# A change to a kernel

A Trainium2 kernel in Tile for eight cores. Each change is traced through the code before it is run; then its result is given, and at the end why.

## The inputs

From the reference program:

~~~python
D_MODEL = 1024
BATCH = 1
SEQ = 512
DEPTH = 1
D_MIX = D_MODEL
SSM_WIDTH = D_MIX // 4
POOL_WIDTH = D_MIX // 4
ATT_WIDTH = D_MIX // 2
N_PROJ = SSM_WIDTH + POOL_WIDTH + 3 * ATT_WIDTH
SSM_GROUP = 16
SSM_GROUPS = SSM_WIDTH // SSM_GROUP
SSM_STATE = 64
SSM_DT_MIN = 1e-3
SSM_DT_MAX = 1e-1
POOL_WINDOWS = (2, 4, 8, 16)
POOL_GROUP = POOL_WIDTH // len(POOL_WINDOWS)
ATT_HEAD_DIM = 64
ATT_HEADS = ATT_WIDTH // ATT_HEAD_DIM
MOBA_BLOCK = 256
MOBA_TOPK = 3
MOBA_Q_CHUNK = 32
REL_BUCKETS = 32
REL_MAX_DIST = 128
MOE_GROUPS = 4
MOE_EXPERTS_PER_GROUP = 4
MOE_EXPERTS = MOE_GROUPS * MOE_EXPERTS_PER_GROUP
MOE_TOPK = 2
D_EXPERT = D_MODEL // 4
RMS_EPS = 1e-6
NEG_INF = -1e30
kernel_name = 'hybrid_s5_pool_moba_hmoe'
~~~

The reference program's inputs, by name, type and shape, before any split over the cores:

~~~text
x: bfloat16 [1, 512, 1024]
rel_bias: bfloat16 [32, 8]
norm1_g: bfloat16 [1, 1024]
w_in: bfloat16 [1, 1024, 2048]
ssm_a_re: bfloat16 [1, 16, 64]
ssm_a_im: bfloat16 [1, 16, 64]
ssm_log_dt: bfloat16 [1, 16]
ssm_b_re: bfloat16 [1, 16, 64, 16]
ssm_b_im: bfloat16 [1, 16, 64, 16]
ssm_c_re: bfloat16 [1, 16, 16, 64]
ssm_c_im: bfloat16 [1, 16, 16, 64]
ssm_d: bfloat16 [1, 256]
ssm_glu_w: bfloat16 [1, 256, 256]
ssm_glu_b: bfloat16 [1, 256]
pool_w: bfloat16 [1, 4, 64, 64]
pool_b: bfloat16 [1, 256]
pool_scale: bfloat16 [1, 256]
w_out: bfloat16 [1, 1024, 1024]
norm2_g: bfloat16 [1, 1024]
moe_group_w: bfloat16 [1, 1024, 4]
moe_group_b: bfloat16 [1, 4]
moe_router_w: bfloat16 [1, 4, 1024, 4]
moe_router_b: bfloat16 [1, 4, 4]
moe_w_gate: bfloat16 [1, 16, 1024, 256]
moe_w_up: bfloat16 [1, 16, 1024, 256]
moe_w_down: bfloat16 [1, 16, 256, 1024]
final_norm_g: bfloat16 [1024]
~~~

## The kernel

This version passes the check below.

~~~python
import ml_dtypes
import numpy as np
import concourse.bass as bass
from concourse import mybir
ET = mybir.EngineType
F32 = mybir.dt.float32
F32R = mybir.dt.float32r
BF = mybir.dt.bfloat16
FP = mybir.dt.float16
A = mybir.AluOpType
AF = mybir.ActivationFunctionType
AX = mybir.AxisListType
CORES = ("core_a", "core_b", "hbm")
GROUPS = [list(range(8))]
SEQ, D = 512, 1024
ROUND = 12582912.0
NEG = -1e30
def input_shard_spec():
    return {
        "rel_bias": (None, CORES),
        "ssm_a_re": (None, CORES, None),
        "ssm_a_im": (None, CORES, None),
        "ssm_log_dt": (None, CORES),
        "ssm_b_re": (None, CORES, None, None),
        "ssm_b_im": (None, CORES, None, None),
        "ssm_c_re": (None, CORES, None, None),
        "ssm_c_im": (None, CORES, None, None),
        "ssm_d": (None, CORES),
        "moe_w_gate": (None, CORES, None, None),
        "moe_w_up": (None, CORES, None, None),
        "moe_w_down": (None, CORES, None, None),
    }
def _t5_bucket(n):
    n = np.maximum(n, 0)
    nf = np.maximum(n, 1).astype(np.float32)
    large = 16 + (np.log(nf / np.float32(16)) / np.float32(np.log(8.0)) * np.float32(16)).astype(np.int32)
    return np.where(n < 16, n, np.minimum(large, 31))
def _constants():
    ident = np.eye(128, dtype=np.float32)
    n = 511 - np.arange(640)
    onehot = np.zeros((33, 640), np.float32)
    onehot[_t5_bucket(n), np.arange(640)] = (n >= 0)
    onehot[32] = (n < 0)
    band = np.zeros((8, 128, 3, 128), np.float32)
    ti = np.arange(128)[:, None]
    to = np.arange(128)[None, :]
    for c in range(8):
        win = 2 ** (1 + c // 2)
        lagd = to - ti
        band[c, :, 0] = ((lagd >= 0) & (lagd < win)) / np.minimum(to + 1, win) - (lagd == 0)
        band[c, :, 1] = ((lagd >= 0) & (lagd < win)) / win - (lagd == 0)
        band[c, :, 2] = ((lagd + 128) < win) / win
    misc = np.zeros((128, 384), np.float32)
    misc[:, 0:128] = 1000.0 + np.arange(128) % 32
    p = np.arange(128)
    misc[:64, 128:256] = np.arange(64)[:, None] < (p % 64)[None, :]
    misc[:, 256:384] = (p % 64)[:, None] == (p % 64)[None, :]
    bf = ml_dtypes.bfloat16
    return dict(ident=ident, identb=ident.astype(bf), onehot=onehot.astype(bf), band=band.reshape(1024, 384), misc=misc,
                tidx=np.arange(SEQ, dtype=np.float32)[None])
def kernel(tc, ins, outs):
    nc = tc.nc
    V, S, T, G, Y = nc.vector, nc.scalar, nc.tensor, nc.gpsimd, nc.sync
    K = {k: nc.inline_tensor(v, name="cst_" + k) for k, v in _constants().items()}
    with tc.sbuf_pool(name="sb", bufs=1) as P, tc.psum_pool(name="ps", bufs=8) as PS, \
            tc.tile_pool(name="dr", bufs=1, space=bass.MemoryType.DRAM) as DR, \
            tc.manual_schedule(engines={ET.PE, ET.DVE, ET.Activation, ET.Pool}):
        def sb(shape, dt, name, tag=None):
            return P.tile(shape, dt, name=name, tag=tag or name)
        def ps(shape=(128, 512), dt=F32, name="bank"):
            return PS.tile(list(shape), dt, name=name, tag="bank")
        x_t = [sb([128, D], BF, f"x{i}") for i in range(4)]
        xr = ins["x"][0].rearrange("(i p) d -> i p d", p=128)
        w_in = sb([128, 8, 256], BF, "w_in")
        wsrc = ins["w_in"][0].rearrange("(c p) n -> p c n", p=128)
        ident = sb([128, 128], F32, "ident")
        g1r = sb([8, 128], BF, "g1r")
        wz = sb([128, 512], BF, "wz")
        V.memset(wz[:], 0.0)
        pid = Y.partition_id()
        rb = sb([32, 1], BF, "rb")
        onehot = sb([33, 640], BF, "onehot")
        identb = sb([128, 128], BF, "identb")
        S.dma_start(out=identb[:], in_=K["identb"][:])
        S.dma_start(out=g1r[:], in_=ins["norm1_g"][0].rearrange("(c p) -> c p", c=8))
        S.dma_start(out=x_t[1][:], in_=xr[1])
        Y.dma_start(out=x_t[0][:], in_=xr[0])
        pid = Y.partition_id()
        rb = sb([32, 1], BF, "rb")
        onehot = sb([33, 640], BF, "onehot")
        Y.dma_start(out=w_in[:, :, 0:64], in_=wsrc[:, :, bass.ds(pid * 64 + 512, 64)])
        Y.dma_start(out=w_in[:, :, 64:96], in_=wsrc[:, :, bass.ds(pid * 32, 32)])
        Y.dma_start(out=w_in[:, :, 96:128], in_=wsrc[:, :, bass.ds(pid * 32 + 256, 32)])
        Y.dma_start(out=w_in[:, :, 128:192], in_=wsrc[:, :, bass.ds(pid * 64 + 1024, 64)])
        Y.dma_start(out=w_in[:, :, 192:256], in_=wsrc[:, :, bass.ds(pid * 64 + 1536, 64)])
        Y.dma_start(out=x_t[2][:], in_=xr[2])
        Y.dma_start(out=x_t[3][:], in_=xr[3])
        Y.dma_start(out=ident[:], in_=K["ident"][:])
        vpid = V.partition_id()
        prm = sb([128, 3], BF, "prm")
        for g in range(2):
            G.dma_start(out=prm[64 * g:64 * g + 64, 2:3],
                        in_=ins["ssm_log_dt"][0:1, g:g + 1].broadcast_to([64, 1]))
        G.dma_start(out=prm[:, 0:1], in_=ins["ssm_a_re"][0].rearrange("g p -> (g p)").unsqueeze(1))
        G.dma_start(out=prm[:, 1:2], in_=ins["ssm_a_im"][0].rearrange("g p -> (g p)").unsqueeze(1))
        G.dma_start(out=rb[:], in_=ins["rel_bias"][:, :])
        G.dma_start(out=onehot[:], in_=K["onehot"][:])
        tidx = sb([128, SEQ], F32, "tidx")
        Y.dma_start(out=tidx[:], in_=K["tidx"][:].broadcast_to([128, SEQ]))
        rbl = sb([33, 128], BF, "rbl")
        G.memset(rbl[32:33, :], NEG)
        mhalf = sb([128, 4], F32, "mhalf")
        G.memset(mhalf[:], -0.5)
        bnat = sb([128, 2, 16], BF, "bnat")
        bn = [sb([128, 128], F32, f"bn{i}") for i in range(2)]
        cn = [sb([128, 128], BF, f"cn{i}") for i in range(2)]
        dvec = sb([128, 1], BF, "dvec")
        for t in (*bn, *cn, dvec):
            G.memset(t[:], 0.0)
        G.dma_start(out=bnat[:, 0, :], in_=ins["ssm_b_re"][0].rearrange("g p h -> (g p) h"))
        G.dma_start(out=bnat[:, 1, :], in_=ins["ssm_b_im"][0].rearrange("g p h -> (g p) h"))
        for i, nm in enumerate(("ssm_c_re", "ssm_c_im")):
            for g in range(2):
                G.dma_start(out=cn[i][64 + 16 * g:80 + 16 * g, 64 * g:64 * g + 64], in_=ins[nm][0, g])
        G.dma_start(out=dvec[64:96, :], in_=ins["ssm_d"][0].unsqueeze(1))
        band = sb([128, 3, 128], F32, "band")
        Y.dma_start(out=band[:].rearrange("p a b -> p (a b)"), in_=K["band"][bass.ds(pid * 128, 128), :])
        gluw = sb([128, 2, 256], BF, "gluw")
        poolw = sb([128, 2, 256], BF, "poolw")
        watt = sb([128, 6, D], BF, "watt")
        wpl = sb([128, 2, D], BF, "wpl")
        G.memset(poolw[:], 0.0)
        gsrc = ins["ssm_glu_w"][0].rearrange("(r q e) n -> q r e n", q=2, e=16)
        asrc = ins["w_out"][0, 512:1024, :].rearrange("(r q e) n -> q r e n", q=4, e=16)
        ssrc = ins["w_out"][0, 0:256, :].rearrange("(r q e) n -> q r e n", q=2, e=16)
        for q in range(4):
            Y.dma_start(out=watt[:, q], in_=asrc[q])
        for q in range(2):
            Y.dma_start(out=gluw[:, q], in_=gsrc[q])
        pwd = sb([128, 2, 64], BF, "pwd")
        psrc = ins["pool_w"][0].rearrange("g c d -> (g c) d").rearrange("(r q e) d -> q r e d", q=2, e=16)
        for q in range(2):
            Y.dma_start(out=pwd[:, q], in_=psrc[q])
        for q in range(2):
            Y.dma_start(out=watt[:, 4 + q], in_=ssrc[q])
        Y.dma_start(out=wpl[:], in_=ins["w_out"][0, 256:512, :].rearrange("(j p) n -> p j n", j=2))
        vp = sb([14, 128], BF, "vp")
        Y.dma_start(out=vp[0:8, :], in_=ins["norm2_g"][0].rearrange("(c p) -> c p", c=8))
        Y.dma_start(out=vp[8:10, :].rearrange("q (r e) -> q r e", e=16),
                    in_=ins["ssm_glu_b"][0].rearrange("(r q e) -> q r e", q=2, e=16))
        Y.dma_start(out=vp[10:12, :], in_=ins["pool_b"][0].rearrange("(j p) -> j p", j=2))
        Y.dma_start(out=vp[12:14, :], in_=ins["pool_scale"][0].rearrange("(j p) -> j p", j=2))
        rt = sb([40, 512], BF, "rt")
        Y.dma_start(out=rt[0:8, :], in_=ins["moe_group_w"][0].rearrange("(c p) g -> c (p g)", c=8))
        Y.dma_start(out=rt[8:40, :], in_=ins["moe_router_w"][0].rearrange("g (c p) e -> (g c) (p e)", c=8))
        rbn = sb([128, 20], BF, "rbn")
        Y.dma_start(out=rbn[:, 0:4], in_=ins["moe_group_b"][0:1, :].broadcast_to([128, 4]))
        Y.dma_start(out=rbn[:, 4:20], in_=ins["moe_router_b"].rearrange("o g e -> o (g e)").broadcast_to([128, 16]))
        misc = sb([128, 384], F32, "misc")
        Y.dma_start(out=misc[:], in_=K["misc"][:])
        g2n = sb([128, 512], BF, "g2n")
        gfn = sb([128, 512], BF, "gfn")
        for h in range(2):
            Y.dma_start(out=g2n[64 * h:64 * h + 64, :], in_=ins["norm2_g"][0:1, 512 * h:512 * h + 512].broadcast_to([64, 512]))
        wg = sb([128, 2, 8, 256], BF, "wg")
        wu = sb([128, 2, 8, 256], BF, "wu")
        wd = sb([128, 4, D], BF, "wd")
        for e in range(2):
            Y.dma_start(out=wg[:, e], in_=ins["moe_w_gate"][0, e].rearrange("(c p) f -> p c f", p=128))
            Y.dma_start(out=wu[:, e], in_=ins["moe_w_up"][0, e].rearrange("(c p) f -> p c f", p=128))
        Y.dma_start(out=wd[:], in_=ins["moe_w_down"][0].rearrange("e (k f) d -> f (e k) d", f=128))
        for h in range(2):
            Y.dma_start(out=gfn[64 * h:64 * h + 64, :], in_=ins["final_norm_g"][512 * h:512 * h + 512].unsqueeze(0).broadcast_to([64, 512]))
        identh = sb([128, 128], FP, "identh")
        onesf = sb([128, 128], F32, "onesf")
        onesb = sb([128, 128], BF, "onesb")
        G.memset(onesf[:], 1.0)
        G.tensor_copy(identh[:], ident[:])
        G.tensor_copy(onesb[:], onesf[:])
        xT = sb([128, 8, SEQ], BF, "xT")
        ss = sb([128, 4], F32, "ss")
        junk = sb([128, D], BF, "junk")
        g1f = sb([128, 8], F32, "g1f")
        t = ps()
        for _ in range(8):
            T.matmul(t[:], wz[:, 0:128], wz[:], start=True, stop=True)
        t = ps((128, 8), BF)
        T.transpose(t[:], g1r[:], identb[0:8, 0:8])
        V.tensor_copy(g1f[:], t[:])
        whi = sb([128, 8, 256], BF, "whi")
        wlo = sb([128, 8, 256], BF, "wlo")
        p1, p2 = ps(), ps()
        def warm(n):
            t = ps()
            for _ in range(n):
                T.matmul(t[:], wz[:, 0:128], wz[:], start=True, stop=True)
        def scale_hi(eng, h, c):
            cs = slice(128 * h, 128 * h + 128)
            if eng is S:
                S.mul(whi[:, c, cs], w_in[:, c, cs], g1f[:, c:c + 1])
            else:
                V.tensor_scalar(whi[:, c, cs], w_in[:, c, cs], g1f[:, c:c + 1], None, A.mult)
        def scale_lo(h, c):
            cs = slice(128 * h, 128 * h + 128)
            V.scalar_tensor_tensor(wlo[:, c, cs], w_in[:, c, cs], g1f[:, c:c + 1], whi[:, c, cs], A.mult, A.subtract)
        def flip(i):
            t = ps((128, 8, 128), BF)
            for c in range(8):
                T.transpose(t[:, c], x_t[i][:, 128 * c:128 * c + 128], identb[:])
            V.tensor_copy(xT[:, :, 128 * i:128 * i + 128], t[:])
        def proj(h, s, cr=range(8)):
            cs = slice(128 * h, 128 * h + 128)
            ts = slice(256 * s, 256 * s + 256)
            pp = (p1, p2)[h]
            for c in cr:
                T.matmul(pp[:, ts], whi[:, c, cs], xT[:, c, ts], start=(c == 0), stop=False)
                T.matmul(pp[:, ts], wlo[:, c, cs], xT[:, c, ts], start=False, stop=(c == 7))
        def square(i):
            S.activation(junk[:], x_t[i][:], AF.Square, accum_out=ss[:, i:i + 1])
        pf = sb([128, 24], F32, "pf")
        def col(i):
            return pf[:, i:i + 1]
        square(0)
        S.activation(col(2), prm[:, 2:3], AF.Exp)
        flip(0)
        warm(2)
        V.tensor_copy(rbl[0:32, :], rb[:].broadcast_to([32, 128]))
        V.tensor_copy(pf[:, 0:2], prm[:, 0:2])
        flip(1)
        square(1)
        for c in range(8):
            scale_hi(S, 0, c)
        V.tensor_scalar(col(3), col(0), col(2), None, A.mult)
        V.tensor_scalar(col(4), col(1), col(2), 1.0 / (2 * np.pi), A.mult, A.mult)
        S.activation(col(5), col(3), AF.Tanh, scale=0.5)
        frow = sb([128, 640], BF, "frow")
        fp1, fp2 = ps(), ps((128, 128))
        T.matmul(fp1[:], rbl[:], onehot[:, 0:512], start=True, stop=True)
        T.matmul(fp2[:], rbl[:], onehot[:, 512:640], start=True, stop=True)
        warm(2)
        S.copy(frow[:, 0:512], fp1[:])
        S.copy(frow[:, 512:640], fp2[:])
        scr = DR.tile([128, 640], BF, name="scr")
        G.dma_start(out=scr[:], in_=frow[:])
        toep = sb([128, 512], BF, "toep")
        sap = scr[:]
        G.dma_start(out=toep[:], in_=bass.AP(sap.tensor, sap.offset + 127, [[639, 128], [1, 512]]))
        for c in range(8):
            scale_lo(0, c)
        for c in range(8):
            scale_hi(S, 1, c)
        proj(0, 0)
        V.tensor_scalar(col(10), col(4), ROUND, ROUND, A.add, A.subtract)
        V.tensor_scalar(col(6), col(5), -1.0, 1.0, A.mult, A.add)
        for c in range(2):
            scale_lo(1, c)
        V.tensor_sub(col(11), col(4), col(10))
        V.reciprocal(col(7), col(6))
        for c in range(2, 5):
            scale_lo(1, c)
        flip(2)
        V.scalar_tensor_tensor(col(8), col(5), 2.0, col(7), A.mult, A.mult)
        for c in range(5, 8):
            scale_lo(1, c)
        flip(3)
        for i in (2, 3):
            square(i)
        proj(1, 0)
        V.tensor_scalar(col(9), col(8), 1.0, None, A.add)
        V.tensor_mul(col(17), col(0), col(0))
        lc = [sb([128, 128], BF, f"lc{i}") for i in range(3)]
        proj(0, 1)
        ph = sb([128, SEQ], F32, "ph")
        phk = sb([128, SEQ], F32, "phk")
        fr = [sb([128, SEQ], F32, f"fr{i}") for i in range(2)]
        cosT = sb([128, SEQ], BF, "cosT")
        sinT = sb([128, SEQ], BF, "sinT")
        V.tensor_scalar(ph[:], tidx[:], col(4), None, A.mult)
        V.tensor_scalar(ss[:], ss[:], 1.0 / D, 1e-6, A.mult, A.add)
        V.tensor_scalar(phk[:], ph[:], ROUND, ROUND, A.add, A.subtract)
        V.tensor_sub(fr[0][:], ph[:], phk[:])
        V.scalar_tensor_tensor(col(17), col(1), col(1), col(17), A.mult, A.add)
        TWO_PI = 6.2831850
        S.activation(col(12), col(11), AF.Sin, scale=TWO_PI)
        S.activation(col(13), col(11), AF.Sin, scale=TWO_PI / 2)
        S.activation(sinT[:], fr[0][:], AF.Sin, scale=TWO_PI)
        rstd = sb([128, 4], F32, "rstd")
        G.tensor_tensor(rstd[:], ss[:], mhalf[:], A.pow)
        dvf = sb([128, 1], F32, "dvf")
        G.tensor_copy(dvf[:], dvec[:])
        diagd = sb([128, 128], F32R, "diagd")
        G.tensor_scalar(diagd[:], ident[:], dvf[:, 0:1], None, A.mult)
        bandr = sb([128, 3, 128], F32R, "bandr")
        G.tensor_copy(bandr[:], band[:])
        ph2 = sb([128, SEQ], F32, "ph2")
        phk2 = sb([128, SEQ], F32, "phk2", tag="phk")
        V.tensor_scalar(ph2[:], fr[0][:], 0.25, None, A.add)
        V.reciprocal(col(18), col(17))
        V.tensor_scalar(phk2[:], ph2[:], ROUND, ROUND, A.add, A.subtract)
        V.scalar_tensor_tensor(col(14), col(13), 2.0, col(13), A.mult, A.mult)
        V.tensor_sub(fr[1][:], ph2[:], phk2[:])
        S.activation(cosT[:], fr[1][:], AF.Sin, scale=TWO_PI)
        S.activation(col(21), col(2), AF.Exp, scale=0.0)
        proj(1, 1, range(3))
        rb_ = ps()
        for i in range(4):
            T.matmul(rb_[:, 128 * i:128 * i + 128], rstd[:, i:i + 1].broadcast_to([128, 128]), ident[:], start=True, stop=True)
        rbc = sb([128, SEQ], F32, "rbc")
        S.copy(rbc[:], rb_[:])
        proj(1, 1, range(3, 8))
        V.tensor_mul(col(16), col(9), col(12))
        V.tensor_mul(col(15), col(14), col(9))
        V.tensor_sub(col(15), col(8), col(15))
        V.tensor_mul(col(19), col(16), col(1))
        V.tensor_mul(col(20), col(15), col(1))
        V.scalar_tensor_tensor(col(19), col(15), col(0), col(19), A.mult, A.add)
        V.scalar_tensor_tensor(col(20), col(16), col(0), col(20), A.mult, A.subtract)
        V.tensor_mul(col(19), col(19), col(18))
        V.tensor_mul(col(20), col(20), col(18))
        btmp = sb([128, 2, 16], F32, "btmp")
        V.tensor_scalar(btmp[:, 0], bnat[:, 1], col(20), None, A.mult)
        V.tensor_scalar(btmp[:, 1], bnat[:, 0], col(20), None, A.mult)
        for g in range(2):
            r = slice(64 * g, 64 * g + 64)
            c = slice(64 + 16 * g, 80 + 16 * g)
            V.scalar_tensor_tensor(bn[0][r, c], bnat[r, 0], pf[r, 19:20], btmp[r, 0], A.mult, A.subtract)
            V.scalar_tensor_tensor(bn[1][r, c], bnat[r, 1], pf[r, 19:20], btmp[r, 1], A.mult, A.add)
        lb = [sb([128, 128], F32R, f"lb{i}") for i in range(2)]
        for i in range(2):
            t = ps((128, 128))
            T.transpose(t[:], bn[i][:], ident[:])
            S.copy(lb[i][:], t[:])
        gq = sb([128, SEQ], F32R, "gq")
        V.tensor_mul(gq[:], p1[:], rbc[:])
        br, bi = ps(), ps()
        T.matmul(br[:], lb[0][:], gq[:], start=True, stop=True)
        T.matmul(bi[:], lb[1][:], gq[:], start=True, stop=True)
        bur = sb([128, SEQ], BF, "bur")
        bui = sb([128, SEQ], BF, "bui")
        S.copy(bur[:], br[:])
        S.copy(bui[:], bi[:])
        for i in range(2):
            t = ps((128, 128), BF)
            T.transpose(t[:], cn[i][:], identb[:])
            if i == 0:
                S.copy(lc[0][:], t[:])
            S.mul(lc[1 + i][:], t[:], -1.0)
        kv = sb([128, SEQ], F32R, "kv")
        V.scalar_tensor_tensor(kv[:], p2[:], 0.125, rbc[:], A.mult, A.mult)
        cat = sb([128, SEQ], FP, "cat")
        m = [sb([128, SEQ], BF, f"m{i}") for i in range(4)]
        wr = sb([128, SEQ], BF, "wr")
        wi = sb([128, SEQ], BF, "wi")
        zr = sb([128, SEQ], BF, "zr")
        zi = sb([128, SEQ], BF, "zi")
        m2 = [sb([128, SEQ], BF, f"n{i}") for i in range(4)]
        rbb = col(9).broadcast_to([128, SEQ])
        nm = sb([128, 4], F32, "nm")
        sm = sb([128, 4], F32, "sm")
        rs = sb([128, 4], F32, "rs")
        pT = sb([128, 4, SEQ], FP, "pT")
        pe = [sb([128, 512], FP, f"pe{i}") for i in range(4)]
        sps = {}
        def score(i):
            n = 128 * (i + 1)
            sps[i] = ps()
            T.matmul(sps[i][:, :n], identb[:], toep[:, 512 - n:], start=True, stop=False)
            T.matmul(sps[i][:, :n], gq[0:64, 128 * i:128 * i + 128], kv[0:64, :n], start=False, stop=True)
        def soft(i):
            n = 128 * (i + 1)
            V.reduce_max(nm[:, i:i + 1], sps[i][:, :n], AX.X, negate=True)
            S.activation(pe[i][:, :n], sps[i][:, :n], AF.Exp, bias=nm[:, i:i + 1], accum_out=sm[:, i:i + 1])
        def turn(i):
            V.reciprocal(rs[:, i:i + 1], sm[:, i:i + 1])
            t = ps((128, 4, 128), FP)
            for j in range(i + 1):
                T.transpose(t[:, j], pe[i][:, 128 * j:128 * j + 128], identh[:])
            S.copy(pT[:, :i + 1, 128 * i:128 * i + 128], t[:, :i + 1])
        av = sb([128, 4, 64], FP, "av")
        def mix(i):
            t = ps((128, 64))
            for j in range(i + 1):
                T.matmul(t[:], pT[:, j, 128 * i:128 * i + 128], vk[:, j], start=(j == 0), stop=(j == i))
            S.mul(av[:, i], t[:], rs[:, i:i + 1])
        def back(i):
            T.transpose(att[:, 128 * i:128 * i + 128], av[:, i], identh[:])
        plr = sb([128, SEQ], F32, "plr")
        S.copy(plr[96:128, :], p1[96:128, :])
        V.tensor_mul(m[0][:], bur[:], cosT[:])
        G.tensor_mul(m[3][:], bur[:], sinT[:])
        V.tensor_mul(m[1][:], bui[:], sinT[:])
        G.tensor_mul(m[2][:], bui[:], cosT[:])
        G.tensor_sub(wi[:], m[2][:], m[3][:])
        score(3)
        V.tensor_add(wr[:], m[0][:], m[1][:])
        score(2)
        soft(3)
        score(1)
        vkp = ps((128, 4, 64))
        for j in range(4):
            T.transpose(vkp[:, j], kv[64:128, 128 * j:128 * j + 128].bitcast(F32), ident[64:128, 64:128])
        score(0)
        soft(2)
        V.tensor_tensor_scan(zr[:], rbb, wr[:], 0.0, A.mult, A.add)
        turn(3)
        vk = sb([128, 4, 64], FP, "vk")
        soft(1)
        S.activation(vk[:], vkp[:], AF.Copy, scale=8.0)
        turn(2)
        V.tensor_tensor_scan(zi[:], rbb, wi[:], 0.0, A.mult, A.add)
        plp = ps((128, 4, 32))
        for j in range(4):
            T.transpose(plp[:, j], plr[96:128, 128 * j:128 * j + 128], ident[96:128, 96:128])
        plt = sb([128, 4, 32], F32R, "plt")
        mix(3)
        soft(0)
        turn(1)
        V.tensor_mul(m2[0][:], zr[:], cosT[:])
        G.tensor_mul(m2[3][:], zi[:], cosT[:])
        mix(2)
        turn(0)
        V.tensor_tensor(plt[:], plp[:], rstd[:].unsqueeze(2).broadcast_to([128, 4, 32]), A.mult)
        pp = ps()
        for j in range(4):
            o = pp[96:128, 128 * j:128 * j + 128]
            T.matmul(o, plt[:, j], bandr[:, 1 if j else 0], start=True, stop=(j == 0))
            if j:
                T.matmul(o, plt[:, j - 1], bandr[:, 2], start=False, stop=True)
        yp_ = ps()
        T.matmul(yp_[:], diagd[:], gq[:], start=True, stop=False)
        V.tensor_mul(m2[2][:], zr[:], sinT[:])
        T.matmul(yp_[:], lc[0][:], m2[0][:], start=False, stop=False)
        mix(1)
        att = ps((64, 512), FP)
        back(3)
        mix(0)
        back(2)
        V.tensor_mul(m2[1][:], zi[:], sinT[:])
        back(1)
        back(0)
        S.copy(cat[96:128, :], pp[96:128, :])
        V.tensor_copy(cat[0:64, :], att[:])
        T.matmul(yp_[:], lc[2][:], m2[2][:], start=False, stop=False)
        T.matmul(yp_[:], lc[1][:], m2[1][:], start=False, stop=False)
        T.matmul(yp_[:], lc[2][:], m2[3][:], start=False, stop=True)
        S.copy(cat[64:96, :], yp_[64:96, :])
        for g in range(4):
            G.tensor_copy(poolw[32 * g:32 * g + 32, :, 64 * g:64 * g + 64], pwd[32 * g:32 * g + 32])
        gwp = sb([128, 2, 2, 8, 16], BF, "gwp")
        for q in range(2):
            G.tensor_copy(gwp[:, q], gluw[:, q].rearrange("p (r q e) -> p q r e", q=2, e=16))
        ub = sb([64, 128], BF, "ub")
        G.tensor_copy(ub[:], misc[0:64, 128:256])
        rc = sb([128, 8, 64], FP, "rc")
        with tc.collective(replica_groups=GROUPS, shared_outs=[rc[:]], sems=1) as cc:
            cc.remote_dma_broadcast_einops(rc[:], cat[:], remote_sem=cc.sems[0], sizes=dict(e=16, t=64),
                                           rearrange="R (q e) (S t) -> S (R e) q t")
            cc.wait_inc(cc.sems[0], 16, acquire=[rc[:]])
        t = ps((128, 14), BF)
        T.transpose(t[:], vp[:], identb[0:14, 0:14])
        vt = sb([128, 14], F32, "vt")
        V.tensor_copy(vt[:], t[:])
        hb = sb([128, 2], F32, "hb")
        V.tensor_scalar(hb[:], vt[:, 8:10], 0.5, None, A.mult)
        t = ps((128, 20, 8), BF)
        rtv = rt[:].rearrange("k (p e) -> k e p", e=4)
        for e in range(4):
            T.transpose(t[:, 5 * e:5 * e + 5].rearrange("p b c -> p (b c)"), rtv[:, e], identb[0:40, 0:40])
        rwg = sb([128, 20, 8], F32, "rwg")
        V.tensor_tensor(rwg[:], t[:], vt[:, 0:8].unsqueeze(1).broadcast_to([128, 20, 8]), A.mult)
        rbias = sb([128, 4, 5], F32, "rbias")
        V.tensor_copy(rbias[:, :, 0], rbn[:, 0:4])
        V.tensor_copy(rbias[:, :, 1:5], rbn[:, 4:20].rearrange("p (g e) -> p e g", e=4))
        xown = sb([128, 8, 64], BF, "xown")
        V.tensor_copy(xown[:], xT[:, :, bass.ds(vpid * 64, 64)])
        ysm = rc[:, 4:6, :]
        gy = sb([128, 2, 64], F32, "gy")
        V.tensor_mul(gy[:], ysm, ysm)
        V.tensor_scalar(gy[:], gy[:], 0.044715, 1.0, A.mult, A.add)
        V.tensor_mul(gy[:], gy[:], ysm)
        S.activation(gy[:], gy[:], AF.Tanh, scale=0.7978845608028654)
        yg = sb([128, 2, 64], FP, "yg")
        yq = sb([128, 2, 64], F32, "yq")
        V.tensor_scalar(yq[:], ysm, 0.25, None, A.mult)
        V.scalar_tensor_tensor(yg[:], gy[:], 1.0, yq[:], A.add, A.mult)
        pq = ps((128, 2, 64))
        for j in range(2):
            for q in range(2):
                T.matmul(pq[:, j], poolw[:, q, 128 * j:128 * j + 128], rc[:, 6 + q], start=(q == 0), stop=(q == 1))
        ypl = sb([128, 2, 64], FP, "ypl")
        for j in range(2):
            V.tensor_scalar(ypl[:, j], pq[:, j], vt[:, 10 + j:11 + j], vt[:, 12 + j:13 + j], A.add, A.mult)
        zp = ps((128, 2, 64))
        for j in range(2):
            for q in range(2):
                T.matmul(zp[:, j], gwp[:, q, j].rearrange("p r e -> p (r e)"), yg[:, q], start=(q == 0), stop=(q == 1))
        th = sb([128, 2, 64], F32, "th")
        yss = sb([128, 2, 64], FP, "yss")
        for j in range(2):
            S.activation(th[:, j], zp[:, j], AF.Tanh, bias=hb[:, j:j + 1], scale=1.0)
        V.scalar_tensor_tensor(yss[:], th[:], 1.0, yg[:], A.add, A.mult)
        xa = [ps((128, 4, 64)) for _ in range(2)]
        for c in range(8):
            o = xa[c // 4][:, c % 4]
            ds = slice(128 * c, 128 * c + 128)
            if c % 4 == 0:
                T.matmul(xa[c // 4][:], identb[:], xown[:, c:c + 4], start=True, stop=False)
            for q in range(4):
                T.matmul(o, watt[:, q, ds], rc[:, q], start=False, stop=False)
            for j in range(2):
                T.matmul(o, wpl[:, j, ds], ypl[:, j], start=False, stop=False)
        x1 = sb([128, 8, 64], F32, "x1")
        x1b = sb([128, 8, 64], BF, "x1b")
        sq = sb([128, 8, 64], BF, "sq")
        for h in range(2):
            for c in range(4 * h, 4 * h + 4):
                for j in range(2):
                    T.matmul(xa[h][:, c % 4], watt[:, 4 + j, 128 * c:128 * c + 128], yss[:, j], start=False, stop=(j == 1 and c % 4 == 3))
            hs = slice(4 * h, 4 * h + 4)
            V.tensor_copy(x1[:, hs], xa[h][:])
            S.copy(x1b[:, hs], x1[:, hs])
            V.tensor_mul(sq[:, hs], x1[:, hs], x1[:, hs])
        lT = ps((20, 64))
        for c in range(8):
            T.matmul(lT[:], rwg[:, :, c], x1[:, c], start=(c == 0), stop=(c == 7))
        s2 = ps((128, 2))
        for h in range(2):
            for c in range(8):
                T.matmul(s2[64 * h:64 * h + 64], sq[:, c], onesb[:, 0:2], start=(c == 0), stop=(c == 7))
        lTs = sb([20, 2, 64], F32, "lTs")
        V.tensor_copy(lTs[:], lT[:].unsqueeze(1).broadcast_to([20, 2, 64]))
        xp = ps((128, 512), BF)
        for c in range(8):
            h, m_ = c // 4, c % 4
            T.transpose(xp[64 * h:64 * h + 64, 128 * m_:128 * m_ + 128], x1b[:, c], identb[:])
        lp = ps((128, 4, 5))
        T.transpose(lp[:].rearrange("p a b -> p (a b)"), lTs[:].rearrange("k a t -> k (a t)"), ident[0:20, 0:20])
        q = sb([128, 16], F32, "q")
        def qc(i):
            return q[:, i:i + 1]
        V.tensor_scalar(qc(0), s2[:, 0:1], 1.0 / D, 1e-6, A.mult, A.add)
        G.tensor_tensor(qc(1), qc(0), mhalf[:, 0:1], A.pow)
        X1R = sb([128, 512], F32, "X1R")
        S.copy(X1R[:], xp[:])
        xg2 = sb([128, 512], F32, "xg2")
        V.tensor_mul(xg2[:], X1R[:], g2n[:])
        lg = sb([128, 4, 5], F32, "lg")
        V.scalar_tensor_tensor(lg[:], lp[:], qc(1), rbias[:], A.mult, A.add)
        V.reduce_max(qc(2), lg[:, :, 0], AX.X)
        og = sb([128, 4], BF, "og")
        V.tensor_scalar(og[:], lg[:, :, 0], qc(2), None, A.is_equal)
        rk = ps((128, 4))
        T.matmul(rk[:], ub[:], og[0:64, :], start=True, stop=True)
        h2r = sb([128, 512], BF, "h2r")
        V.tensor_scalar(h2r[:], xg2[:], qc(1), None, A.mult)
        rm = sb([128, 4], F32, "rm")
        V.scalar_tensor_tensor(rm[:], og[:], 1000.0, rk[:], A.mult, A.add)
        iota = misc[:, 0:128].rearrange("p (g s) -> p g s", g=4)
        wcb = sb([64, 4], BF, "wcb")
        def dispatch(rnd):
            Pm = sb([128, 4, 32], BF, f"Pm{rnd}")
            if rnd:
                V.tensor_scalar(rm[:], rm[:], -32.0, None, A.add)
            V.tensor_tensor(Pm[:], rm[:].unsqueeze(2).broadcast_to([128, 4, 32]), iota, A.is_equal)
            hsend = sb([128, 4, 2, 8, 32], BF, f"hsend{rnd}", tag="hsend")
            hin = sb([128, 8, 8, 32], BF, f"hin{rnd}", tag="hin")
            Pd = sb([64, 2, 4, 2, 16], BF, f"Pd{rnd}")
            for i in range(2):
                G.tensor_copy(Pd[:, :, :, i], Pm[0:64].rearrange("p g (h s) -> p h g s", h=2))
            hv = hsend[:].rearrange("p g i c s -> p i c g s")
            for h in range(2):
                hp = ps((128, 4, 128))
                for k in range(4):
                    T.matmul(hp[:, k], h2r[64 * h:64 * h + 64, 128 * k:128 * k + 128],
                             Pm[64 * h:64 * h + 64].rearrange("p g s -> p (g s)"), start=True, stop=True)
                hpv = hp[:].rearrange("p c (g s) -> p c g s", g=4)
                (S.copy if h else V.tensor_copy)(hv[:, 0, 4 * h:4 * h + 4], hpv)
                V.tensor_copy(hsend[:, :, 1, 4 * h:4 * h + 4], hsend[:, :, 0, 4 * h:4 * h + 4])
            with tc.collective(replica_groups=GROUPS, shared_outs=[hin[:]], sems=1) as cc:
                cc.remote_dma_broadcast_einops(hin[:].rearrange("p r c s -> p r (c s)"), hsend[:].rearrange("p g i c s -> p (g i) (c s)"),
                                               remote_sem=cc.sems[0], rearrange="R p S f -> S p R f")
                cc.wait_inc(cc.sems[0], 16, acquire=[hin[:]])
            return Pm, Pd, hin
        def combine(rnd, Pm, Pd):
            cp = ps((128, 4, 128))
            for e in range(4):
                T.matmul(cp[:, e], wcb[:, e:e + 1].broadcast_to([64, 128]), Pm[0:64].rearrange("p g s -> p (g s)"), start=True, stop=True)
            csd = sb([128, 4, 2, 66], BF, f"csd{rnd}")
            cin = sb([128, 8, 66], BF, f"cin{rnd}")
            cpv = cp[:].rearrange("p (i e) (g s) -> p i g e s", i=2, g=4)
            for i in range(2):
                (S.copy if i else V.tensor_copy)(csd[:, :, i, 0:64].rearrange("p g (e s) -> p g e s", e=2), cpv[:, i])
            V.tensor_copy(csd[:, :, :, 64:66], mxc[:].unsqueeze(2).unsqueeze(3).broadcast_to([128, 4, 2, 2]))
            with tc.collective(replica_groups=GROUPS, shared_outs=[cin[:]], sems=1) as cc:
                cc.remote_dma_broadcast_einops(cin[:], csd[:].rearrange("p g i f -> p (g i) f"),
                                               remote_sem=cc.sems[0], rearrange="R p S f -> S p R f")
                cc.wait_inc(cc.sems[0], 16, acquire=[cin[:]])
            pb = ps((128, 2, 64))
            for hs in range(2):
                T.matmul(pb[:, hs], Pd[:, hs].rearrange("p g i s -> p (g i s)"), identb[0:64, 0:64], start=True, stop=True)
            Pb = sb([128, 2, 64], BF, f"Pb{rnd}")
            S.copy(Pb[:], pb[:])
            return Pb, cin
        def experts(rnd, hin, cin):
            act = sb([128, 4, 2, 8, 16], BF, f"act{rnd}", tag="act")
            for e in range(2):
                for k in range(2):
                    gu = ps((128, 2, 8, 32))
                    fs = slice(128 * k, 128 * k + 128)
                    for w_, wt in enumerate((wg, wu)):
                        for c in range(8):
                            T.matmul(gu[:, w_], wt[:, e, c, fs], hin[:, :, c, :], start=(c == 0), stop=(c == 7))
                    tt = sb([128, 8, 32], BF, f"tt{e}{k}")
                    S.activation(tt[:], gu[:, 0], AF.Tanh, scale=0.5)
                    V.scalar_tensor_tensor(tt[:], tt[:], 1.0, gu[:, 0], A.add, A.mult)
                    V.tensor_mul(tt[:], tt[:], gu[:, 1])
                    V.tensor_mul(act[:, 2 * e + k].rearrange("p h r s -> p r h s"), tt[:].rearrange("p r (h s) -> p r h s", h=2),
                                 cin[:, :, 32 * e:32 * e + 32].rearrange("p r (h s) -> p r h s", h=2))
            yb = sb([128, 2, D], BF, f"yb{rnd}", tag="yb")
            YR = sb([128, 2, D], BF, f"YR{rnd}")
            with tc.collective(replica_groups=GROUPS, shared_outs=[YR[:]], sems=4) as cc:
                for hs in range(2):
                    for dh in range(2):
                        yo = ps()
                        for k in range(4):
                            T.matmul(yo[:], act[:, k, hs].rearrange("p r s -> p (r s)"), wd[:, k, 512 * dh:512 * dh + 512], start=(k == 0), stop=(k == 3))
                        (S.copy if dh else V.tensor_copy)(yb[:, hs, 512 * dh:512 * dh + 512], yo[:])
                        dsl = slice(512 * dh, 512 * dh + 512)
                        cc.remote_dma_broadcast_einops(YR[:, hs, dsl], yb[:, hs, dsl], remote_sem=cc.sems[2 * hs + dh], sizes=dict(s=16),
                                                       rearrange="R (S s) d -> S (R s) d")
                for hs in range(2):
                    for dh in range(2):
                        cc.wait_inc(cc.sems[2 * hs + dh], 16, acquire=[YR[:, hs, 512 * dh:512 * dh + 512]])
            return YR
        def scatter(Pb, YR):
            xo = ps()
            for hs in range(2):
                for h in range(2):
                    T.matmul(xo[64 * h:64 * h + 64, :], Pb[:, hs], YR[:, hs, 512 * h:512 * h + 512], start=(hs == 0), stop=(hs == 1))
            return xo
        Pm, Pd, hin = dispatch(0)
        V.tensor_scalar(qc(3), qc(2), -1.0, None, A.mult)
        eg = sb([128, 4], F32, "eg")
        S.activation(eg[:], lg[:, :, 0], AF.Exp, bias=qc(3), accum_out=qc(4))
        V.reciprocal(qc(5), qc(4))
        em = sb([128, 4, 4], F32, "em")
        V.tensor_tensor(em[:], lg[:, :, 1:5], og[:].unsqueeze(1).broadcast_to([128, 4, 4]), A.mult)
        es = sb([128, 4], F32, "es")
        V.reduce_sum(es[:], em[:], AX.X)
        V.reduce_max(qc(6), es[:], AX.X)
        o1 = sb([128, 4], F32, "o1")
        V.tensor_scalar(o1[:], es[:], qc(6), None, A.is_equal)
        e2 = sb([128, 4], F32, "e2")
        V.scalar_tensor_tensor(e2[:], o1[:], -3e38, es[:], A.mult, A.add)
        V.reduce_max(qc(7), e2[:], AX.X)
        o2 = sb([128, 4], F32, "o2")
        V.tensor_scalar(o2[:], e2[:], qc(7), None, A.is_equal)
        V.tensor_sub(qc(8), qc(7), qc(6))
        S.activation(qc(9), qc(8), AF.Exp)
        V.tensor_scalar(qc(10), qc(9), 1.0, None, A.add)
        V.reciprocal(qc(11), qc(10))
        V.scalar_tensor_tensor(qc(12), qc(11), 0.5, qc(5), A.mult, A.mult)
        V.tensor_mul(qc(13), qc(12), qc(9))
        V.tensor_scalar(o1[:], o1[:], qc(12), None, A.mult)
        V.scalar_tensor_tensor(wcb[:], o2[0:64], q[0:64, 13:14], o1[0:64], A.mult, A.add)
        mc = ps((128, 4))
        T.matmul(mc[:], onesb[0:64], og[0:64, :], start=True, stop=True)
        mxc = sb([128, 1], F32, "mxc")
        V.reduce_max(mxc[:], mc[:], AX.X)
        Pb, cin = combine(0, Pm, Pd)
        fl = sb([1, 1], F32, "fl")
        fi = sb([1, 1], mybir.dt.int32, "fi")
        V.reduce_max(fl[:], cin[0:1, :, 64], AX.X)
        V.tensor_scalar(fi[:], fl[:], 32.0, None, A.is_gt)
        YR = experts(0, hin, cin)
        flag = nc.values_load(fi[:], min_val=0, max_val=1)
        with tc.If(flag):
            Pm2, Pd2, hin2 = dispatch(1)
            Pb2, cin2 = combine(1, Pm2, Pd2)
            YR2 = experts(1, hin2, cin2)
            xo2 = scatter(Pb2, YR2)
            V.tensor_add(X1R[:], xo2[:], X1R[:])
        xo = scatter(Pb, YR)
        x2 = sb([128, 512], F32, "x2")
        V.tensor_add(x2[:], xo[:], X1R[:])
        sj = sb([128, 512], BF, "sj")
        qf = sb([128, 4], F32, "qf")
        S.activation(sj[:], x2[:], AF.Square, accum_out=qf[:, 0:1])
        xg = sb([128, 512], F32, "xg")
        V.tensor_mul(xg[:], x2[:], gfn[:])
        t = ps((128, 1))
        T.matmul(t[:], misc[:, 256:384], qf[:, 0:1], start=True, stop=True)
        V.tensor_scalar(qf[:, 1:2], t[:], 1.0 / D, 1e-6, A.mult, A.add)
        G.tensor_tensor(qf[:, 2:3], qf[:, 1:2], mhalf[:, 0:1], A.pow)
        om = sb([128, 512], BF, "om")
        V.tensor_scalar(om[:], xg[:], qf[:, 2:3], None, A.mult)
        oall = sb([128, 8, 512], BF, "oall")
        with tc.collective(replica_groups=GROUPS, shared_outs=[oall[:]], sems=1) as cc:
            cc.remote_dma_broadcast_einops(oall[:], om[:], remote_sem=cc.sems[0], repeat="R p d -> S p R d")
            cc.wait_inc(cc.sems[0], 16, acquire=[oall[:]])
        ov = outs[0][0].rearrange("(r t) d -> t r d", r=8)
        Y.dma_start(out=ov[:, :, 0:512], in_=oall[0:64])
        S.dma_start(out=ov[:, :, 512:1024], in_=oall[64:128])
~~~

## The check

Each version is built for the chip and then run in the instruction-level simulator with its race detector on. The run must end, and the outputs must be finite and agree with the reference within bounds. A version can fail by a data race, a semaphore race, a deadlock, NaN or inf, wrong values, a read of memory that it has not written, or a refusal by the build. The simulator fills memory that was never written with NaN and refuses most reads of bytes that still belong to an earlier tile. Tile gives a tile its slot at its first write; tiles of one tag take their slots in the order in which the code first writes them, while other ready work may be reordered; a deadlock over slots is found when the kernel is built.

## Change 1, to the kernel above

~~~diff
--- before.py
+++ after.py
@@ -2,6 +2,8 @@
 import numpy as np
 import concourse.bass as bass
 from concourse import mybir
+from concourse.kernels.custom_comms.operand import get_peer_info
+from concourse.libnrt import PhysicalAddress, logical_to_physical_core_id
 ET = mybir.EngineType
 F32 = mybir.dt.float32
 F32R = mybir.dt.float32r
@@ -490,6 +492,15 @@
         ypl = sb([128, 2, 64], FP, "ypl")
         for j in range(2):
             V.tensor_scalar(ypl[:, j], pq[:, j], vt[:, 10 + j:11 + j], vt[:, 12 + j:13 + j], A.add, A.mult)
+        xa = [ps((128, 4, 64)) for _ in range(2)]
+        def attpart(h, cr):
+            for c in cr:
+                for q in range(4):
+                    T.matmul(xa[h][:, c], watt[:, q, 512 * h + 128 * c:512 * h + 128 * c + 128], rc[:, q], start=False, stop=False)
+        for h in range(2):
+            T.matmul(xa[h][:], identb[:], xown[:, 4 * h:4 * h + 4], start=True, stop=False)
+        attpart(0, range(4))
+        attpart(1, range(2))
         zp = ps((128, 2, 64))
         for j in range(2):
             for q in range(2):
@@ -499,27 +510,23 @@
         for j in range(2):
             S.activation(th[:, j], zp[:, j], AF.Tanh, bias=hb[:, j:j + 1], scale=1.0)
         V.scalar_tensor_tensor(yss[:], th[:], 1.0, yg[:], A.add, A.mult)
-        xa = [ps((128, 4, 64)) for _ in range(2)]
+        attpart(1, range(2, 4))
         for c in range(8):
-            o = xa[c // 4][:, c % 4]
-            ds = slice(128 * c, 128 * c + 128)
-            if c % 4 == 0:
-                T.matmul(xa[c // 4][:], identb[:], xown[:, c:c + 4], start=True, stop=False)
-            for q in range(4):
-                T.matmul(o, watt[:, q, ds], rc[:, q], start=False, stop=False)
             for j in range(2):
-                T.matmul(o, wpl[:, j, ds], ypl[:, j], start=False, stop=False)
+                T.matmul(xa[c // 4][:, c % 4], wpl[:, j, 128 * c:128 * c + 128], ypl[:, j], start=False, stop=False)
         x1 = sb([128, 8, 64], F32, "x1")
         x1b = sb([128, 8, 64], BF, "x1b")
         sq = sb([128, 8, 64], BF, "sq")
         for h in range(2):
-            for c in range(4 * h, 4 * h + 4):
+            for c in range(4):
                 for j in range(2):
-                    T.matmul(xa[h][:, c % 4], watt[:, 4 + j, 128 * c:128 * c + 128], yss[:, j], start=False, stop=(j == 1 and c % 4 == 3))
-            hs = slice(4 * h, 4 * h + 4)
-            V.tensor_copy(x1[:, hs], xa[h][:])
-            S.copy(x1b[:, hs], x1[:, hs])
-            V.tensor_mul(sq[:, hs], x1[:, hs], x1[:, hs])
+                    T.matmul(xa[h][:, c], watt[:, 4 + j, 512 * h + 128 * c:512 * h + 128 * c + 128], yss[:, j], start=False, stop=(j == 1 and c == 3))
+        V.tensor_copy(x1[:, 0:4], xa[0][:])
+        V.tensor_copy(x1[:, 4:8], xa[1][:])
+        S.activation(sq[:, 0:4], x1[:, 0:4], AF.Square)
+        V.tensor_mul(sq[:, 4:8], x1[:, 4:8], x1[:, 4:8])
+        S.copy(x1b[:, 0:4], x1[:, 0:4])
+        S.copy(x1b[:, 4:8], x1[:, 4:8])
         lT = ps((20, 64))
         for c in range(8):
             T.matmul(lT[:], rwg[:, :, c], x1[:, c], start=(c == 0), stop=(c == 7))
@@ -540,10 +547,9 @@
             return q[:, i:i + 1]
         V.tensor_scalar(qc(0), s2[:, 0:1], 1.0 / D, 1e-6, A.mult, A.add)
         G.tensor_tensor(qc(1), qc(0), mhalf[:, 0:1], A.pow)
-        X1R = sb([128, 512], F32, "X1R")
-        S.copy(X1R[:], xp[:])
         xg2 = sb([128, 512], F32, "xg2")
-        V.tensor_mul(xg2[:], X1R[:], g2n[:])
+        V.tensor_mul(xg2[:], xp[:], g2n[:])
+        X1R = sb([128, 512], BF, "X1R")
         lg = sb([128, 4, 5], F32, "lg")
         V.scalar_tensor_tensor(lg[:], lp[:], qc(1), rbias[:], A.mult, A.add)
         V.reduce_max(qc(2), lg[:, :, 0], AX.X)
@@ -552,7 +558,8 @@
         rk = ps((128, 4))
         T.matmul(rk[:], ub[:], og[0:64, :], start=True, stop=True)
         h2r = sb([128, 512], BF, "h2r")
-        V.tensor_scalar(h2r[:], xg2[:], qc(1), None, A.mult)
+        S.mul(h2r[:], xg2[:], qc(1))
+        S.copy(X1R[:], xp[:])
         rm = sb([128, 4], F32, "rm")
         V.scalar_tensor_tensor(rm[:], og[:], 1000.0, rk[:], A.mult, A.add)
         iota = misc[:, 0:128].rearrange("p (g s) -> p g s", g=4)
@@ -595,50 +602,73 @@
                 cc.remote_dma_broadcast_einops(cin[:], csd[:].rearrange("p g i f -> p (g i) f"),
                                                remote_sem=cc.sems[0], rearrange="R p S f -> S p R f")
                 cc.wait_inc(cc.sems[0], 16, acquire=[cin[:]])
+            return cin
+        def back_select(rnd, Pd):
             pb = ps((128, 2, 64))
             for hs in range(2):
                 T.matmul(pb[:, hs], Pd[:, hs].rearrange("p g i s -> p (g i s)"), identb[0:64, 0:64], start=True, stop=True)
             Pb = sb([128, 2, 64], BF, f"Pb{rnd}")
             S.copy(Pb[:], pb[:])
-            return Pb, cin
-        def experts(rnd, hin, cin):
+            return Pb
+        def experts(rnd, hin, mid):
             act = sb([128, 4, 2, 8, 16], BF, f"act{rnd}", tag="act")
+            tts = []
+            def weigh(i, cin):
+                e = i // 2
+                V.tensor_mul(act[:, i].rearrange("p h r s -> p r h s"), tts[i][:].rearrange("p r (h s) -> p r h s", h=2),
+                             cin[:, :, 32 * e:32 * e + 32].rearrange("p r (h s) -> p r h s", h=2))
             for e in range(2):
                 for k in range(2):
-                    gu = ps((128, 2, 8, 32))
+                    gu = [ps((128, 8, 32)) for _ in range(2)]
                     fs = slice(128 * k, 128 * k + 128)
                     for w_, wt in enumerate((wg, wu)):
                         for c in range(8):
-                            T.matmul(gu[:, w_], wt[:, e, c, fs], hin[:, :, c, :], start=(c == 0), stop=(c == 7))
+                            T.matmul(gu[w_][:], wt[:, e, c, fs], hin[:, :, c, :], start=(c == 0), stop=(c == 7))
                     tt = sb([128, 8, 32], BF, f"tt{e}{k}")
-                    S.activation(tt[:], gu[:, 0], AF.Tanh, scale=0.5)
-                    V.scalar_tensor_tensor(tt[:], tt[:], 1.0, gu[:, 0], A.add, A.mult)
-                    V.tensor_mul(tt[:], tt[:], gu[:, 1])
-                    V.tensor_mul(act[:, 2 * e + k].rearrange("p h r s -> p r h s"), tt[:].rearrange("p r (h s) -> p r h s", h=2),
-                                 cin[:, :, 32 * e:32 * e + 32].rearrange("p r (h s) -> p r h s", h=2))
+                    tts.append(tt)
+                    S.activation(tt[:], gu[0][:], AF.Tanh, scale=0.5)
+                    V.scalar_tensor_tensor(tt[:], tt[:], 1.0, gu[0][:], A.add, A.mult)
+                    V.tensor_mul(tt[:], tt[:], gu[1][:])
+                    if e == 0 and k == 0:
+                        Pb, cin = mid()
+                    else:
+                        if e == 0:
+                            weigh(0, cin)
+                        weigh(2 * e + k, cin)
             yb = sb([128, 2, D], BF, f"yb{rnd}", tag="yb")
             YR = sb([128, 2, D], BF, f"YR{rnd}")
             with tc.collective(replica_groups=GROUPS, shared_outs=[YR[:]], sems=4) as cc:
-                for hs in range(2):
-                    for dh in range(2):
-                        yo = ps()
-                        for k in range(4):
-                            T.matmul(yo[:], act[:, k, hs].rearrange("p r s -> p (r s)"), wd[:, k, 512 * dh:512 * dh + 512], start=(k == 0), stop=(k == 3))
-                        (S.copy if dh else V.tensor_copy)(yb[:, hs, 512 * dh:512 * dh + 512], yo[:])
-                        dsl = slice(512 * dh, 512 * dh + 512)
-                        cc.remote_dma_broadcast_einops(YR[:, hs, dsl], yb[:, hs, dsl], remote_sem=cc.sems[2 * hs + dh], sizes=dict(s=16),
-                                                       rearrange="R (S s) d -> S (R s) d")
+                yo = {}
+                def down(i, ks):
+                    hs, dh = i // 2, i % 2
+                    if i not in yo:
+                        yo[i] = ps()
+                    for k in ks:
+                        T.matmul(yo[i][:], act[:, k, hs].rearrange("p r s -> p (r s)"), wd[:, k, 512 * dh:512 * dh + 512],
+                                 start=(k == 0), stop=(k == 3))
+                down(0, range(3))
+                down(1, range(3))
+                for i in range(4):
+                    hs, dh = i // 2, i % 2
+                    down(i, range(4) if hs else (3,))
+                    dsl = slice(512 * dh, 512 * dh + 512)
+                    (S.copy if dh else V.tensor_copy)(yb[:, hs, dsl], yo[i][:])
+                    cc.remote_dma_broadcast_einops(YR[:, hs, dsl], yb[:, hs, dsl], remote_sem=cc.sems[i], sizes=dict(s=16),
+                                                   rearrange="R (S s) d -> S (R s) d")
                 for hs in range(2):
                     for dh in range(2):
                         cc.wait_inc(cc.sems[2 * hs + dh], 16, acquire=[YR[:, hs, 512 * dh:512 * dh + 512]])
-            return YR
-        def scatter(Pb, YR):
+            return Pb, cin, YR
+        def scatter(Pb, YR, res):
             xo = ps()
+            if res is not None:
+                T.matmul(xo[:], identb[:], res[:], start=True, stop=False)
             for hs in range(2):
                 for h in range(2):
-                    T.matmul(xo[64 * h:64 * h + 64, :], Pb[:, hs], YR[:, hs, 512 * h:512 * h + 512], start=(hs == 0), stop=(hs == 1))
+                    T.matmul(xo[64 * h:64 * h + 64, :], Pb[:, hs], YR[:, hs, 512 * h:512 * h + 512], start=(hs == 0 and res is None), stop=(hs == 1))
             return xo
         Pm, Pd, hin = dispatch(0)
+        warm(7)
         V.tensor_scalar(qc(3), qc(2), -1.0, None, A.mult)
         eg = sb([128, 4], F32, "eg")
         S.activation(eg[:], lg[:, :, 0], AF.Exp, bias=qc(3), accum_out=qc(4))
@@ -667,37 +697,52 @@
         T.matmul(mc[:], onesb[0:64], og[0:64, :], start=True, stop=True)
         mxc = sb([128, 1], F32, "mxc")
         V.reduce_max(mxc[:], mc[:], AX.X)
-        Pb, cin = combine(0, Pm, Pd)
         fl = sb([1, 1], F32, "fl")
         fi = sb([1, 1], mybir.dt.int32, "fi")
-        V.reduce_max(fl[:], cin[0:1, :, 64], AX.X)
-        V.tensor_scalar(fi[:], fl[:], 32.0, None, A.is_gt)
-        YR = experts(0, hin, cin)
+        def mid():
+            cin = combine(0, Pm, Pd)
+            Pb = back_select(0, Pd)
+            V.reduce_max(fl[:], cin[0:1, :, 64], AX.X)
+            V.tensor_scalar(fi[:], fl[:], 32.0, None, A.is_gt)
+            return Pb, cin
+        Pb, cin, YR = experts(0, hin, mid)
         flag = nc.values_load(fi[:], min_val=0, max_val=1)
         with tc.If(flag):
             Pm2, Pd2, hin2 = dispatch(1)
-            Pb2, cin2 = combine(1, Pm2, Pd2)
-            YR2 = experts(1, hin2, cin2)
-            xo2 = scatter(Pb2, YR2)
+            Pb2, cin2, YR2 = experts(1, hin2, lambda: (back_select(1, Pd2), combine(1, Pm2, Pd2)))
+            xo2 = scatter(Pb2, YR2, None)
             V.tensor_add(X1R[:], xo2[:], X1R[:])
-        xo = scatter(Pb, YR)
-        x2 = sb([128, 512], F32, "x2")
-        V.tensor_add(x2[:], xo[:], X1R[:])
+        xo = scatter(Pb, YR, X1R)
         sj = sb([128, 512], BF, "sj")
         qf = sb([128, 4], F32, "qf")
-        S.activation(sj[:], x2[:], AF.Square, accum_out=qf[:, 0:1])
-        xg = sb([128, 512], F32, "xg")
-        V.tensor_mul(xg[:], x2[:], gfn[:])
+        S.activation(sj[:], xo[:], AF.Square, accum_out=qf[:, 0:1])
         t = ps((128, 1))
         T.matmul(t[:], misc[:, 256:384], qf[:, 0:1], start=True, stop=True)
         V.tensor_scalar(qf[:, 1:2], t[:], 1.0 / D, 1e-6, A.mult, A.add)
-        G.tensor_tensor(qf[:, 2:3], qf[:, 1:2], mhalf[:, 0:1], A.pow)
+        xg = sb([128, 512], F32, "xg")
+        V.tensor_mul(xg[:], xo[:], gfn[:])
         om = sb([128, 512], BF, "om")
-        V.tensor_scalar(om[:], xg[:], qf[:, 2:3], None, A.mult)
         oall = sb([128, 8, 512], BF, "oall")
-        with tc.collective(replica_groups=GROUPS, shared_outs=[oall[:]], sems=1) as cc:
-            cc.remote_dma_broadcast_einops(oall[:], om[:], remote_sem=cc.sems[0], repeat="R p d -> S p R d")
-            cc.wait_inc(cc.sems[0], 16, acquire=[oall[:]])
+        with tc.collective(replica_groups=GROUPS, shared_outs=[oall[:]], sems=4) as cc:
+            G.tensor_tensor(qf[:, 2:3], qf[:, 1:2], mhalf[:, 0:1], A.pow)
+            V.tensor_scalar(om[:], xg[:], qf[:, 2:3], None, A.mult)
+            for arm in tc.SwitchCoreId([ET.Pool], n=512):
+                r = arm.logical % 8
+                base = arm.logical - r
+                cores = [PhysicalAddress.from_phys(logical_to_physical_core_id(base + i, arm.node_id_4), node_id=arm.node_id_4)
+                         for i in range(8)]
+                to = get_peer_info(cores[r], cores[0])
+                total = sum(bin(get_peer_info(c, cores[0]).peer_dma_mask).count("1") for c in cores)
+                for i in range(4):
+                    pr = slice(32 * i, 32 * i + 32)
+                    cc.remote_dma(oall[pr, r], om[pr], remote_sem=cc.sems[i], pid=to.peer_pid, routing_id=to.peer_routing_id,
+                                  dma_engine_mask=to.peer_dma_mask)
+                if r == 0:
+                    for i in range(4):
+                        cc.wait_inc(cc.sems[i], total, acquire=[oall[32 * i:32 * i + 32]])
         ov = outs[0][0].rearrange("(r t) d -> t r d", r=8)
-        Y.dma_start(out=ov[:, :, 0:512], in_=oall[0:64])
-        S.dma_start(out=ov[:, :, 512:1024], in_=oall[64:128])
+        with tc.If(pid == 0):
+            for i in range(4):
+                t0 = 32 * i % 64
+                h = 32 * i // 64
+                Y.dma_start(out=ov[t0:t0 + 32, :, 512 * h:512 * h + 512], in_=oall[32 * i:32 * i + 32])
~~~

### Trace

1. The diff in order.
 - Imports `get_peer_info`, `PhysicalAddress`, `logical_to_physical_core_id`.
 - `xa` moves above `zp`. The attention matmuls split into `attpart`, and the pool and SSM parts follow.
 - `x1`, `sq`, `x1b` are produced by two engines in a new order.
 - `X1R` becomes bf16 and is copied after `h2r`. `xg2` reads `xp` in PSUM, and `h2r` moves to ScalarE.
 - `back_select` splits from `combine`. `experts` takes `mid`, uses two banks per gate/up pair, and delays weighting.
 - `down` splits the down projection. `scatter` may add `res`. `warm(7)` is added.
 - The tail reads `xo` directly. The broadcast of `om` becomes four sends to core 0, and only core 0 stores.

2. Does `xa` still receive every term exactly once? `xa[h]` is [128,4,64], 1 KiB of a 2 KiB bank. For h=0, `identb` against `xown[:, 0:4]` with `start=True` covers all 256 columns, and h=1 takes `4:8`. `attpart(0, range(4))` gives c=0..3. `attpart(1, range(2))` gives global chunks 4, 5 and the later call gives 6, 7. Columns are `512 * h + 128 * c`: for h=1, c=2 that is 768, global chunk 6. The pool loop covers c=0..7 by `xa[c // 4][:, c % 4]`. The SSM loop's last trip, h=1, c=3, reads columns 896:1024. The start matmul sets the bits for every column used, so all later ones add. `zp` opens in between, but in its own bank, so its start flag clears nothing of `xa`.

3. Are the eight slots enough here? Live at `zp`: `pq` until `ypl`, two `xa`, then `zp`. That is at most four. `th` frees `zp`, and `x1` frees `xa`. Then `lT`, `s2`, `xp`, `lp`, `rk` come. `xp` now lives until `S.copy(X1R[:], xp[:])`, which follows `S.mul(h2r[:], xg2[:], qc(1))`. That needs `xg2` and `qc(1)`, neither of which waits on a later PE tile. Five live banks fit.

4. Operands of those lines. `V.tensor_mul(xg2[:], xp[:], g2n[:])` has one PSUM input, which the Trainium skill's PSUM page permits, and writes SBUF. The ScalarE square and copies read SBUF `x1`, written by the two preceding V copies. VectorE and ScalarE both read the `xp` bank, and the skill says colliding reads are also errors. The two reads are on one tile, and Tile serializes a same-bank pair of engines within a tensor. `S.mul` with a [128,1] column has the shape `scale_hi` uses.

5. `X1R` precision. `xp` is already bf16, so the bf16 copy loses nothing. Inside the `If`, `V.tensor_add(X1R[:], xo2[:], X1R[:])` now rounds to bf16 once. The matmul against `identb` preserves bf16 values exactly. That rounding is of the size of the final bf16 output's own.

6. `experts` by hand. i=0: `gu[0]`, `gu[1]` get eight matmuls each, `tt00` is finished, then `mid()`. i=1: `weigh(0, cin)`, `weigh(1, cin)`. i=2 and i=3: `weigh(2)`, `weigh(3)`. So `act[:, 0..3]` are all written before `down`. `weigh` uses e = i // 2, giving 0,0,1,1, which matches `2 * e + k`. `tts` holds four separately tagged tiles, so delayed reads of `tt00` see its own bytes.

7. Does `mid` use anything unset? Round 0: `wcb`, `mxc`, `fl`, `fi`, `Pm`, `Pd` all exist before `experts(0, hin, mid)`, and `cin` is filled by `combine` with its wait for 16 before `reduce_max`. Round 1: the lambda returns `(back_select, combine)`, so `Pb, cin` unpack in order. `combine` now returns only `cin`, and both callers agree. `values_load(fi[:])` still follows the write of `fi`.

8. Can the moved collective jam? `combine(0)` needs `wcb` and `Pm`, then its wait needs the peers' sends. Each peer reaches that send after its own `hin`, and `hin` depends only on `dispatch`. No core's `combine` needs another's `YR`. PSUM at that point: both `gu` tiles have had their last V reader, and `cp` and `pb` come next. Two earlier `gu` banks, `cp`, `pb` and the next two make six at worst. `warm(7)` takes one bank with no reader.

9. `down`: `yo[0]` gets k=0..2, `yo[1]` gets k=0..2, then i=0 gets k=3, i=1 gets k=3, and i=2 and 3 take k=0..3. Start is on k=0 and stop on k=3 in each bank. Two open groups sit in different banks. Each copy to `yb` follows its stop, and `cc.sems[i]` equals `2 * hs + dh`, matching the waits.

10. `scatter` with `res`: the first matmul writes 128 partitions by 512 columns with start, and the halves follow with `start=False`. Bits are set in all four quadrants, so hs=0 and hs=1 add. In round 1 `res is None` keeps start at hs=0 on partitions 0:64 and 64:128, which are different quadrants, so neither clears the other.

11. Tail reads. ScalarE squares `xo` and VectorE multiplies it; they share one tile, so the same serializing applies. `xg` is one PSUM input times `gfn`. `qf[:, 2:3]` comes from Pool, reading `qf[:, 1:2]` in SBUF, legal there. `om` follows.

12. The final sends. Core r writes `oall[pr, r]`, [32,512], from `om[pr]`. The slices i=0..3 cover 0:128. Do eight cores collide on core 0? The index r differs for each. Is the count right? `total` sums the mask's bits over the eight senders. The broadcast waits for 16 from eight senders, which would match two engines each. In this collective each semaphore has one wait and one set of increments. How `remote_dma` counts its mask is not printed.

13. The other cores never wait on those semaphores, and get no increments there. Their `oall` stays unwritten; the sole read is under `tc.If(pid == 0)`, so it is not executed there. On core 0 `acquire=[oall[32 * i:32 * i + 32]]` precedes the stores. `pid` is the Y engine's value and the body holds only Y DMAs. How `tc.If` treats other engines is not shown.

14. Store indices: i=0,1 give t0 = 0, 32 with h=0; i=2,3 give t0 = 0, 32 with h=1. Partition 64h+t maps to half h, token t, as `om` is laid out. All of `ov` is covered on core 0. Whether the check looks at other cores' outputs is not in the printed lines.

15. Weighing: no fault was followed to an end. The riskiest new access is the Y store of `oall` on core 0, closed by the `cc.wait_inc(cc.sems[i], total, acquire=...)` line. What remains is the unseen behaviour of the count and of the switch and `If` on one engine's register. The forecast is a pass; a hang on the count would be the likeliest alternative.

Verdict before the run: it passes the check (chance of passing: 75 in 100).

### Result

The version passed the check.

## Why change 1 passed

A near version read memory that it had not written, or went out of bounds:

~~~text
concourse.bass_interp.WorkerFailure: Worker process crashed during simulation: 2 (exit code 1), 3 (exit code 1), 4 (exit code 1), 5 (exit code 1), 6 (exit code 1), 7 (exit code 1), 8 (exit code 1)
Worker 2 raised RuntimeError: Attempt to read data for sbuf tensor oall_1244 (id: 169) accessed memory that's uninitialized
(The other workers' errors are in this exception's `raised`, and on stderr.)
~~~

From that version to this one:

~~~diff
--- before.py
+++ after.py
@@ -724,5 +724,5 @@
         om = sb([128, 512], BF, "om")
         oall = sb([128, 8, 512], BF, "oall")
-        with tc.collective(replica_groups=GROUPS, shared_outs=[oall[:]], sems=1) as cc:
+        with tc.collective(replica_groups=GROUPS, shared_outs=[oall[:]], sems=4) as cc:
             G.tensor_tensor(qf[:, 2:3], qf[:, 1:2], mhalf[:, 0:1], A.pow)
             V.tensor_scalar(om[:], xg[:], qf[:, 2:3], None, A.mult)
@@ -733,9 +733,16 @@
                          for i in range(8)]
                 to = get_peer_info(cores[r], cores[0])
-                cc.remote_dma(oall[:, r], om[:], remote_sem=cc.sems[0], pid=to.peer_pid, routing_id=to.peer_routing_id, dma_engine_mask=to.peer_dma_mask)
+                total = sum(bin(get_peer_info(c, cores[0]).peer_dma_mask).count("1") for c in cores)
+                for i in range(4):
+                    pr = slice(32 * i, 32 * i + 32)
+                    cc.remote_dma(oall[pr, r], om[pr], remote_sem=cc.sems[i], pid=to.peer_pid, routing_id=to.peer_routing_id,
+                                  dma_engine_mask=to.peer_dma_mask)
                 if r == 0:
-                    total = sum(bin(get_peer_info(c, cores[0]).peer_dma_mask).count("1") for c in cores)
-                    cc.wait_inc(cc.sems[0], total, acquire=[oall[:]])
+                    for i in range(4):
+                        cc.wait_inc(cc.sems[i], total, acquire=[oall[32 * i:32 * i + 32]])
         ov = outs[0][0].rearrange("(r t) d -> t r d", r=8)
-        Y.dma_start(out=ov[:, :, 0:512], in_=oall[0:64])
-        S.dma_start(out=ov[:, :, 512:1024], in_=oall[64:128])
+        with tc.If(pid == 0):
+            for i in range(4):
+                t0 = 32 * i % 64
+                h = 32 * i // 64
+                Y.dma_start(out=ov[t0:t0 + 32, :, 512 * h:512 * h + 512], in_=oall[32 * i:32 * i + 32])
~~~

The weakest place is `oall` on cores 1 to 7. Every arm sends to `cores[0]`: `cc.remote_dma(oall[pr, r], om[pr], ..., pid=to.peer_pid, ...)`. Only core 0's copy is ever filled; elsewhere nothing writes `oall`. What keeps this right is `with tc.If(pid == 0):` around the stores, the only readers of `oall`.

The near version used the same destination, but stored unconditionally with `Y.dma_start(out=ov[:, :, 0:512], in_=oall[0:64])` and its `S.dma_start` twin. Its message says that worker 2 read uninitialized data from `oall_1244`, and workers 2 to 8 crashed. Worker 1 is not in the list; likely it is core 0. That is seven failures for the seven cores that receive nothing.

On core 0 the order comes from `cc.wait_inc(cc.sems[i], total, acquire=[oall[32 * i:32 * i + 32]])`. That call executes nothing itself; it makes later accesses to those 32 partitions wait for the count. The four slices cover partitions 0 to 127 and the four stores read the same slices. Splitting one semaphore into four does not explain the repair: no semaphore fills the other cores' bytes.

The rule, that a `dma_start`'s read of unwritten SBUF is refused, comes from the message and the near version's stores; who writes `oall` comes from the code.

On a chip. No chip run of this version is shown, and a pass in the simulator leaves that open.

The trace in hindsight. Step 13 decided it: other cores' `oall` "stays unwritten" and its sole reader sits under `tc.If(pid == 0)`. Step 15 then credited only the `cc.wait_inc` line, which protects core 0 alone; the `If` protects the other seven.

Step 13 is false in "never wait on those semaphores, and get no increments there": the join pads the other arms up to the largest total, and announced counts are waited for at the kernel's end.

Steps 12, 13 and 14 left open the mask count, the `If` on the Y queue and outputs stored by core 0 alone; the pass settles all three for the simulator and this check. Step 4's and 11's serialized bank reads rest on Tile's same-bank tracking.

To carry over. When a broadcast is replaced by sends to one core, check that every later read of the destination buffer is limited to that core, since a completion count on the receiver does nothing for bytes the other cores never receive.
